# A change to a kernel

A Trainium2 kernel in Tile for eight cores. Each change is traced through the code before it is run; then its result is given, and at the end why.

## The inputs

From the reference program:

~~~python
D_MODEL = 1024
BATCH = 1
SEQ = 1024
DEPTH = 1
N_META = 16
CHUNK = 64
PAD_FRONT = CHUNK - N_META
N_BRANCH = 3
BRANCH_WIDTH = D_MODEL
NORM_EPS = 1e-6
DT_MIN = 0.001
DT_MAX = 0.1
SSD_HEAD_DIM = 64
SSD_HEADS = BRANCH_WIDTH // SSD_HEAD_DIM
SSD_WIDTH = SSD_HEADS * SSD_HEAD_DIM
SSD_GROUPS = 2
SSD_STATE = 128
SSD_CONV = 4
SSD_XBC = SSD_WIDTH + 2 * SSD_GROUPS * SSD_STATE
SC_WIDTH = BRANCH_WIDTH
SC_CONV = 3
DN_HEAD_DIM = 128
DN_HEADS = BRANCH_WIDTH // DN_HEAD_DIM
DN_WIDTH = DN_HEADS * DN_HEAD_DIM
DN_CONV = 4
IN_SIZES = (
    SSD_WIDTH,
    SSD_XBC,
    SSD_HEADS,
    SC_WIDTH,
    SC_WIDTH,
    SC_WIDTH,
    SC_WIDTH,
    3 * DN_WIDTH,
    DN_WIDTH,
    DN_HEADS,
    DN_HEADS,
    N_BRANCH * D_MODEL,
)
IN_WIDTH = sum(IN_SIZES)
kernel_name = "hybrid_ssd_shortconv_gdn_block"
_first_inputs = setup_float32
_narrow_inputs = setup_float32
~~~

The reference program's inputs, by name, type and shape, before any split over the cores:

~~~text
x: bfloat16 [1, 1024, 1024]
meta_tokens: bfloat16 [16, 1024]
norm_pre: bfloat16 [1, 1024]
norm_post: bfloat16 [1, 1024]
w_in: bfloat16 [1, 1024, 13856]
ssd_conv_w: bfloat16 [1, 4, 1536]
ssd_conv_b: bfloat16 [1, 1536]
ssd_dt_bias: bfloat16 [1, 16]
ssd_a_log: bfloat16 [1, 16]
ssd_d: bfloat16 [1, 16]
ssd_norm: bfloat16 [1, 1024]
sc_conv_w: bfloat16 [1, 3, 1024]
dn_conv_w: bfloat16 [1, 4, 3072]
dn_dt_bias: bfloat16 [1, 8]
dn_a_log: bfloat16 [1, 8]
dn_norm: bfloat16 [1, 128]
w_branch: bfloat16 [1, 3, 1024, 1024]
w_out: bfloat16 [1, 1024, 1024]
~~~

## The kernel

This version passes the check below. Parts that the changes do not touch are left out, as marked.

~~~python
import ml_dtypes
import numpy as np
from concourse import bass, mybir
F32 = mybir.dt.float32
BF = mybir.dt.bfloat16
ACT = mybir.ActivationFunctionType
OP = mybir.AluOpType
GROUPS = [list(range(8))]
C = 104
NC_ = 5
PT = C * NC_
OWN = PT // 8
OH = OWN + 3
HB = 4 * OWN
D = 1024
EPS = 1e-6
NCH = 2 * NC_
LEVELS = [1, 2, 4, 8, 16, 32, 64]
OFF = dict(z=0, x=1024, B=2048, C=2304, dt=2560, scb=2576, scc=3600, sch=4624, scg=5648,
           q=6672, k=7696, v=8720, dnz=9744, b=10768, a=10776, gate=10784)
def input_shard_spec():
    return {}
# ... lines 23 to 28 left out
        same = (s // (2 * b)) == (l // (2 * b))
# ... lines 30 to 37 left out
def kernel(tc, ins, outs):
# ... lines 39 to 47 left out
    t_flag = nc.inline_tensor(np.broadcast_to(np.stack([np.arange(8) == 0, np.arange(8) != 0], 1)
                                              .astype(np.float32)[:, None, :], (8, 128, 2)).copy(), name="c_flag")
    pid = nc.sync.partition_id()
    w_in = ins["w_in"]
    x_d = ins["x"][0]
    out_d = outs[0][0]
    with tc.sbuf_pool(name="big", bufs=1) as big, tc.sbuf_pool(name="cst", bufs=1) as cst, \
            tc.sbuf_pool(name="wk", bufs=2) as wk, \
            tc.psum_pool(name="psA", bufs=1) as psA, tc.psum_pool(name="psG", bufs=4) as psG:
        def ctile(shape, dt, name):
            return cst.tile(shape, dt, name=name)
        def pg(shape, dt=F32):
            return psG.tile(shape, dt, name="g", tag="g")
        XG, WB0, WB1, WB2, WO, SM = 16384, 33024, 49408, 65792, 82176, 98560
        def btile(shape, dt, name, off):
            return big.tile(shape, dt, name=name, offset=off)
        xo = [ctile([OH, D], BF, f"xo{p}") for p in range(2)]
        xa = btile([16, D], BF, "xa", WO)
        mt = btile([16, D], BF, "mt", WO + 2048)
        flag = ctile([128, 2], F32, "flag")
        gpre = ctile([128, 8], BF, "gpre")
        ident = ctile([128, 128], BF, "ident")
        warm = ctile([16, 2], F32, "warm")
        nc.vector.memset(warm[:, 0:1], 0.0)
        nc.scalar.activation(warm[:, 1:2], warm[:, 0:1], ACT.Tanh)
        pida = nc.scalar.partition_id()
        nc.scalar.dma_start(out=flag[:], in_=t_flag[bass.ds(pida, 1), :, :].rearrange("a p f -> p (a f)"))
        nc.sync.dma_start(out=xa[:], in_=x_d[bass.ds(((pid + 7) % 8) * OWN + OWN - 16, 16), :])
        nc.sync.dma_start(out=xo[0][16:32, :], in_=x_d[bass.ds(pid * OWN, 16), :])
        nc.sync.dma_start(out=xo[0][32:OWN, :], in_=x_d[bass.ds(pid * OWN + 16, OWN - 32), :])
        nc.sync.dma_start(out=xo[0][OWN:OH, :], in_=x_d[bass.ds(((pid + 7) % 8) * OWN + OWN - 19, 3), :])
        nc.sync.dma_start(out=xo[1][0:OWN, :], in_=x_d[bass.ds(pid * OWN + PT - 16, OWN), :])
        nc.sync.dma_start(out=xo[1][OWN:OH, :], in_=x_d[bass.ds(pid * OWN + PT - 19, 3), :])
        nc.gpsimd.dma_start(out=mt[:], in_=ins["meta_tokens"][:, :])
        nc.gpsimd.dma_start(out=ident[:], in_=t_ident[:, :])
        nc.gpsimd.dma_start(out=gpre[:], in_=ins["norm_pre"][0].rearrange("(k p) -> p k", p=128))
        dnw = ctile([128, 1], BF, "dnw")
        snw = ctile([128, 8], BF, "snw")
        wt = {}
        wg2 = ctile([128, 8, 128], BF, "w_g2")
        slots = {nm: 2048 * i for i, nm in enumerate(("k", "q", "v", "x", "scc", "sch", "dnz", "z"))}
        slots.update({nm: 2048 * i for i, nm in enumerate(("scb", "scg", "g0", "g1"))})
        def load_w(nm, col, after=None):
            wt[nm] = wg2 if nm == "g2" else btile([128, 8, 128], BF, f"w_{nm}", slots[nm])
            if after is not None:
                nc.vector.tensor_copy(wt[nm][:, 0, 0:1], after)
            nc.sync.dma_start(out=wt[nm][:], in_=w_in[0, :, bass.ds(col, 128)].rearrange("(k p) c -> p k c", p=128))
        wbc = btile([128, 8, 512], BF, "wbc", WB2)
        wsr = btile([128, 8, 32], BF, "wsr", WB2 + 14592)
        cwb = btile([5, 4, 128], BF, "cwb", WO + 12288)
        nc.scalar.dma_start(out=wsr[:, :, 0:16],
                            in_=w_in[0, :, OFF["dt"]:OFF["dt"] + 16].rearrange("(k p) c -> p k c", p=128))
        nc.scalar.dma_start(out=wsr[:, :, 16:32],
                            in_=w_in[0, :, OFF["b"]:OFF["b"] + 16].rearrange("(k p) c -> p k c", p=128))
        nc.scalar.dma_start(out=cwb[0:4, :, :], in_=ins["ssd_conv_w"][0, :, 1024:1536].rearrange("k (n c) -> k n c", n=4))
        nc.scalar.dma_start(out=cwb[4:5, :, :], in_=ins["ssd_conv_b"][0:1, 1024:1536].rearrange("k (n c) -> k n c", n=4))
        cwr = btile([5, 5, 128], BF, "cwr", WO + 10240)
        nc.vector.memset(cwr[:], 0.0)
        CW = ("q", "k", "v", "x", "s")
        nc.sync.dma_start(out=cwr[0:4, 0:3, :],
                          in_=ins["dn_conv_w"][0].rearrange("k (g r c) -> k g r c", g=3, r=8)[:, :, bass.ds(pid, 1), :]
                          .rearrange("k g r c -> k (g r) c"))
        load_w("k", pid * 128 + OFF["k"])
        nc.sync.dma_start(out=cwr[0:4, 3, :], in_=ins["ssd_conv_w"][0, :, bass.ds(pid * 128, 128)])
        nc.sync.dma_start(out=cwr[4:5, 3, :], in_=ins["ssd_conv_b"][0:1, bass.ds(pid * 128, 128)])
        nc.sync.dma_start(out=cwr[0:3, 4, :], in_=ins["sc_conv_w"][0, :, bass.ds(pid * 128, 128)])
        load_w("q", pid * 128 + OFF["q"])
        onesf = ctile([C, 128], F32, "onesf")
        nc.vector.memset(onesf[:], 1.0)
        ones = ctile([128, HB], BF, "ones")
        nc.vector.memset(ones[:], 1.0)
        onesb = ones[:, 0:128]
        mhalf = ctile([128, 1, 16], F32, "mhalf")
        nc.gpsimd.memset(mhalf[:], -0.5)
        R96 = ctile([96, C], BF, "R96")
        nc.gpsimd.memset(R96[:], 0.0)
        nc.vector.tensor_scalar(mt[:], mt[:], flag[0:16, 0:1], None, OP.mult)
        nc.vector.tensor_scalar(xa[:], xa[:], flag[0:16, 1:2], None, OP.mult)
        nc.vector.tensor_tensor(xo[0][0:16, :], mt[:], xa[:], OP.add)
        xg = [btile([128, 8, 8, OWN], BF, f"xg{p}", XG + 8320 * p) for p in range(2)]
        xs = [ctile([128, 8, OWN], BF, f"xs{p}") for p in range(2)]
        r_in = {(nm, p): ctile([128, 8, n * OWN], BF, f"r_{nm}{p}")
                for nm, n in (("gs", 4), ("ssd", 1), ("dn", 1)) for p in range(2)}
        lanes = list(r_in)
        kq = ctile([128, 2, 2 * PT], BF, "kq")
        post = {"k": kq[:, 0, :], "q": kq[:, 1, :]}
        for nm in ("v", "x", "B", "C"):
            post[nm] = ctile([128, 2 * PT], BF, f"p_{nm}")[:]
        rsm = ctile([OWN, 8, 2, 4], F32, "rsm")
        def pview(nm, p):
            return post[nm][:, p * PT:(p + 1) * PT].rearrange("p (r t) -> p r t", r=8)
        blk = tc.collective(replica_groups=GROUPS,
                            shared_outs=[xg[0][:], xg[1][:]] + [t[:] for t in r_in.values()] + [rsm[:]]
                            + [pview(nm, p) for nm in ("B", "C") for p in range(2)], sems=14)
        cc = blk.__enter__()
        xc, ptx = [], []
        def gather(p):
            cc.remote_dma_broadcast_einops(xg[p][:].rearrange("p r k t -> p r (k t)"),
                                           xs[p][:].rearrange("p k t -> p (k t)"),
                                           remote_sem=cc.sems[p], repeat="R p c -> S p R c")
            cc.wait_inc(cc.sems[p], 16, acquire=[xg[p][:]])
        gpf = ctile([128, 8], F32, "gpf")
        nc.vector.tensor_scalar(gpf[:], gpre[:], flag[:, 1:2], None, OP.mult)
        for p in range(2):
            xn = btile([OH, D], BF, f"xn{p}", WO + 4096 + 2048 * p)
            ss = wk.tile([OH, 1], F32, name="ssx", tag="ssx")
            nc.scalar.activation(xn[:], xo[p][:], ACT.Square, accum_out=ss[:])
            nc.vector.tensor_scalar(ss[:], ss[:], 1.0 / D, EPS, OP.mult, OP.add)
            rs = wk.tile([OH, 1], F32, name="rsx", tag="rsx")
            nc.gpsimd.tensor_tensor(rs[:], ss[:], mhalf[0:OH, 0, 0:1], OP.pow)
            nc.vector.tensor_scalar(xn[:], xo[p][:], rs[:], None, OP.mult)
            pt = pg([128, 8, OH], BF)
            ptx.append(pt)
            for k in range(8):
                nc.tensor.transpose(pt[:, k, :], xn[:, 128 * k:128 * k + 128], ident[0:OH, 0:OH])
            nc.vector.tensor_tensor(xs[p][:], pt[:, :, 0:OWN],
                                    gpre[:].unsqueeze(2).to_broadcast([128, 8, OWN]), OP.mult)
            if p == 0:
                gather(0)
            t = btile([128, 8, OH], BF, f"xc{p}", WB2 + 12416 + 1088 * p)
            nc.vector.tensor_copy(t[:, :, 3:OH], xs[p][:])
            nc.vector.tensor_tensor(t[:, :, 0:3], pt[:, :, OWN:OH],
                                    (gpf if p == 0 else gpre)[:].unsqueeze(2).to_broadcast([128, 8, 3]), OP.mult)
            xc.append(t)
        pss = pg([OWN, 2, 32])
        for p in range(2):
            for k in range(8):
                nc.tensor.matmul(pss[:, p, :], lhsT=xs[p][:, k, :], rhs=wsr[:, k, :], start=k == 0, stop=k == 7,
                                 skip_group_check=True)
        sS = ctile([OWN, 8, 2, 4], F32, "sS")
        for p in range(2):
            nc.vector.tensor_copy(sS[:, :, p, 0:2], pss[:, p, 0:16].rearrange("p (s i) -> p s i", i=2))
        nc.vector.tensor_copy(sS[:, :, :, 2], pss[:, :, 24:32].rearrange("p q s -> p s q"))
        nc.vector.tensor_copy(sS[:, :, :, 3], pss[:, :, 16:24].rearrange("p q s -> p s q"))
        inc = cc.remote_dma_broadcast_einops(rsm[:].rearrange("p r q i -> p r (q i)"), sS[:].rearrange("p s q i -> p (s q i)"),
                                             remote_sem=cc.sems[10], rearrange="R p (S i) -> S p R i")
        cc.wait_inc(cc.sems[10], inc, acquire=[rsm[:]])
        gather(1)
        identf = ctile([128, 128], F32, "identf")
        nc.vector.tensor_copy(identf[:, 0:1], xs[1][:, 0, 0:1])
        nc.sync.dma_start(out=identf[:], in_=t_identf[:, :])
        load_w("v", pid * 128 + OFF["v"], xs[1][:, 0, 0:1])
        nc.vector.tensor_copy(wbc[:, 0:8:4, 0], xs[1][:, 0, 0:2])
        for hf in range(2):
            nc.sync.dma_start(out=wbc[:, 4 * hf:4 * hf + 4, :],
                              in_=w_in[0, 512 * hf:512 * hf + 512, OFF["B"]:OFF["B"] + 512]
                              .rearrange("(k p) c -> p k c", p=128))
        cwbf = ctile([128, 4, 8], F32, "cwbf")
        pcb = pg([128, 4, 8], BF)
        for n in range(4):
            nc.tensor.transpose(pcb[:, n, 0:5], cwb[:, n, :], ident[0:5, 0:5])
        nc.scalar.activation(cwbf[:, :, 0:5], pcb[:, :, 0:5], ACT.Copy, scale=0.5)
        dgb = btile([128, 4, 5, 128], BF, "dgb", WO)
        for n in range(4):
            for k in range(5):
                if n < 2:
                    nc.scalar.activation(dgb[:, n, k, :], ident[:], ACT.Copy, scale=cwbf[:, n, k:k + 1])
        def own_bc(p):
            ps = pg([128, 4, OH])
            for n in range(4):
                for k in range(8):
                    nc.tensor.matmul(ps[:, n, :], lhsT=wbc[:, k, 128 * n:128 * n + 128], rhs=xc[p][:, k, :],
                                     start=k == 0, stop=k == 7, skip_group_check=True)
            hb_ = btile([128, 4, OH], BF, f"bch{p}", WB2 + 15104)
            nc.scalar.activation(hb_[:], ps[:], ACT.Copy)
            def second():
                pc = pg([128, 4, OWN])
                for n in range(4):
                    for k in range(5):
                        nc.tensor.matmul(pc[:, n, :], lhsT=dgb[:, n, k, :], rhs=hb_[:, n, k:k + OWN] if k < 4 else ones[:, 0:OWN],
                                         start=k == 0, stop=k == 4, skip_group_check=True)
                th = btile([128, 4, OWN], BF, f"bct{p}", WB2 + 15648)
                nc.scalar.activation(th[:], pc[:], ACT.Tanh)
                inc = 0
                for i, nm in enumerate(("B", "C")):
                    snd = btile([128, 2, 4, OWN], BF, f"s{nm}{p}", WB2 + 8192 + 1056 * (2 * p + i))
                    for q in range(2):
                        nc.vector.scalar_tensor_tensor(snd[:, q], th[:, 2 * i + q, :].unsqueeze(1).to_broadcast([128, 4, OWN]),
                                                       1.0, pc[:, 2 * i + q, :].unsqueeze(1).to_broadcast([128, 4, OWN]),
                                                       OP.add, OP.mult)
                    inc += cc.remote_dma_broadcast_einops(pview(nm, p), snd[:].rearrange("p a b t -> p (a b t)"),
                                                          remote_sem=cc.sems[8 + p], rearrange="R p (S t) -> S p R t")
                cc.wait_inc(cc.sems[8 + p], inc, acquire=[pview(nm, p) for nm in ("B", "C")])
            return second
# ... lines 232 to 234 left out
        def diag(names):
            n0, n1 = 0, len(names)
            pcw = pg([128, 5, 8], BF)
            for n in range(n0, n1):
                nc.tensor.transpose(pcw[:, n, 0:5], cwr[:, n, :], ident[0:5, 0:5])
            nc.vector.tensor_scalar(cwf[:, n0:n1, 0:5], pcw[:, n0:n1, 0:5], 0.5, None, OP.mult)
            for nm in names:
                n = CW.index(nm)
                kk = taps[nm]
                t = ctile([128, kk, 128], BF, f"dg_{nm}")
                for k in range(kk):
                    nc.vector.tensor_scalar(t[:, k, :], ident[:], cwf[:, n, k:k + 1], None, OP.mult)
                dg[nm] = t
        diag(("k", "q", "v", "x", "s"))
        for n in range(2, 4):
            for k in range(5):
                nc.vector.tensor_scalar(dgb[:, n, k, :], ident[:], cwbf[:, n, k:k + 1], None, OP.mult)
        pw = pg([128, 512])
        for i in range(10):
            nc.tensor.matmul(pw[:], lhsT=onesb, rhs=xs[0][:].rearrange("p k t -> p (k t)")[:, 0:512],
                             start=True, stop=True)
        m2 = ctile([C, 2, C], BF, "m2")
        lev = ctile([C, len(LEVELS), C], BF, "lev")
        sel = ctile([96, 30], BF, "sel")
        tri = ctile([C, C], F32, "tri")
        load_w("x", pid * 128 + OFF["x"])
        load_w("z", pid * 128 + OFF["z"])
        nc.sync.dma_start(out=tri[:], in_=t_tri[:, :])
        nc.sync.dma_start(out=sel[:], in_=t_sel[:, :])
        nc.sync.dma_start(out=m2[:], in_=t_m2[:, :, :])
        nc.sync.dma_start(out=lev[:], in_=t_lev[:, :, :])
        bias3 = ctile([128, 3], BF, "bias3")
        alog3 = ctile([128, 3], BF, "alog3")
        for t, sname, dname in ((bias3, "ssd_dt_bias", "dn_dt_bias"), (alog3, "ssd_a_log", "dn_a_log")):
            nc.sync.dma_start(out=t[:, 0:2], in_=ins[sname][0:1, bass.ds(pid * 2, 2)].to_broadcast([128, 2]))
            nc.sync.dma_start(out=t[:, 2:3], in_=ins[dname][0:1, bass.ds(pid, 1)].to_broadcast([128, 1]))
        dvec = ctile([128, 1], BF, "dvec")
        for h in range(2):
            nc.sync.dma_start(out=dvec[64 * h:64 * h + 64, :],
                              in_=ins["ssd_d"][0:1, bass.ds(pid * 2 + h, 1)].to_broadcast([64, 1]))
        nc.sync.dma_start(out=snw[:], in_=ins["ssd_norm"][0].rearrange("(r p) -> p r", p=128))
        nc.sync.dma_start(out=dnw[:], in_=ins["dn_norm"][0].rearrange("(p a) -> p a", a=1))
        for nm in ("dnz", "scc", "sch"):
            load_w(nm, pid * 128 + OFF[nm])
        wb = [None] * 3
        def load_big(nm, src, off):
            t = btile([128, 8, D], BF, nm, off)
            for hf in range(4):
                nc.gpsimd.tensor_copy(t[:, 2 * hf, 0:1], post["x"][:, 0:1])
                nc.sync.dma_start(out=t[:, 2 * hf:2 * hf + 2, :],
                                  in_=src[256 * hf:256 * hf + 256, :].rearrange("(k p) c -> p k c", p=128))
            return t
        def load_wb(n, off):
            wb[n] = load_big(f"wb{n}", ins["w_branch"][0, n], off)
        turn = [0]
        def pair(shape=(128, HB)):
            turn[0] ^= 1
            return [psA.tile(list(shape), F32, name="pa", tag=f"pa{turn[0]}{h}") for h in range(2)]
        def proj(nm, p):
            ps = pair()
            w = wt[nm]
            for k in range(8):
                for h in range(2):
                    nc.tensor.matmul(ps[h][:], lhsT=w[:, k, :], rhs=xg[p][:, 4 * h:4 * h + 4, k, :],
                                     start=k == 0, stop=k == 7)
            return ps
        hist = {}
        halo = {}
        def evac(nm, ps, fill_):
            hl = 2 if nm == "s" else 3
            t = wk.tile([128, 3 + PT], BF, name="hist", tag="hist", bufs=3)
            if nm not in halo:
                halo[nm] = ctile([128, 3], BF, f"halo_{nm}")
                nc.vector.memset(t[:, 0:hl], 0.0)
                last = True
            else:
                nc.vector.tensor_copy(t[:, 0:hl], halo[nm][:, 0:hl])
                last = False
            for h in range(2):
                fill_(t[:, hl + h * HB:hl + h * HB + HB], ps[h], h)
            if last:
                nc.vector.tensor_copy(halo[nm][:, 0:hl], t[:, PT:PT + hl])
            return t
        def conv(nm, t):
            hl = 2 if nm == "s" else 3
            ps = pair()
            kk = taps[nm]
            for k in range(kk):
                for h in range(2):
                    nc.tensor.matmul(ps[h][:], lhsT=dg[nm][:, k, :], rhs=t[:, h * HB + k:h * HB + k + HB] if k <= hl else ones[:],
                                     start=k == 0, stop=k == kk - 1)
            return ps
        def silu(o, ps, scale):
            th = wk.tile([128, HB], BF, name="th", tag="th", bufs=3)
            nc.scalar.activation(th[:], ps[:], ACT.Tanh, scale=scale)
            nc.vector.scalar_tensor_tensor(o, th[:], 1.0, ps[:], OP.add, OP.mult)
        def convproj(nm, p):
            ps = proj(nm, p)
            hs = evac(nm, ps, lambda o, q, h: nc.scalar.activation(o, q[:], ACT.Copy))
            def second():
                pc = conv(nm, hs)
                for h in range(2):
                    t0 = p * PT + h * HB
                    silu(post[nm][:, t0:t0 + HB], pc[h], 1.0)
            return second
        zz = {}
        def zproj(nm, p):
            ps = proj(nm, p)
            zz[nm] = wk.tile([128, PT], BF, name=f"zz_{nm}", tag=f"zz_{nm}", bufs=1)
            for h in range(2):
                silu(zz[nm][:, h * HB:h * HB + HB], ps[h], 0.5)
        yb = {nm: [ctile([128, PT], BF, f"y_{nm}{p}") for p in range(2)] for nm in ("ssd", "dn")}
        gs = [None, None]
        def newgs(p):
            gs[p] = wk.tile([128, 8, 4, OWN], BF, name="gs", tag="gs", bufs=1)
        def gates(n, p):
            ps = proj(f"g{n}", p)
            for h in range(2):
                nc.scalar.activation(gs[p][:, 4 * h:4 * h + 4, n, :], ps[h][:].rearrange("p (r t) -> p r t", t=OWN),
                                     ACT.Tanh, scale=0.5)
        def scproj(p):
            csb, bsb, hs = [], [], []
            def scc():
                ps = proj("scc", p)
                for h in range(2):
                    t = wk.tile([128, HB], BF, name="csb", tag="csb")
                    nc.scalar.activation(t[:], ps[h][:], ACT.Copy)
                    csb.append(t)
            def sch():
                ps = proj("sch", p)
                hs.append(evac("s", ps, lambda o, q, h: nc.vector.tensor_tensor(o, q[:], csb[h][:], OP.mult)))
            def scb():
                ps = proj("scb", p)
                for h in range(2):
                    t = wk.tile([128, HB], BF, name="bsb", tag="bsb")
                    nc.scalar.activation(t[:], ps[h][:], ACT.Copy)
                    bsb.append(t)
            def scs():
                pc = conv("s", hs[0])
                for h in range(2):
                    nc.vector.tensor_tensor(csb[h][:], pc[h][:], bsb[h][:], OP.mult)
            def scg():
                ps = proj("scg", p)
                for h in range(2):
                    silu(bsb[h][:], ps[h], 0.5)
                    nc.gpsimd.tensor_tensor(gs[p][:, 4 * h:4 * h + 4, 3, :],
                                            csb[h][:].rearrange("p (r t) -> p r t", t=OWN),
                                            bsb[h][:].rearrange("p (r t) -> p r t", t=OWN), OP.mult)
            return [scc, sch, scb, scs, scg]
        rkk = [ctile([C, NC_, 2], F32, f"rkk{p}") for p in range(2)]
        nrm = [ctile([C, NC_, 2], F32, f"nrm{p}") for p in range(2)]
# ... lines 386 to 390 left out
        dt2 = [ctile([C, NC_, 2], F32, f"dt2{p}") for p in range(2)]
        def prep(p):
            tl = slice(p * PT, (p + 1) * PT)
            sq = btile([128, 2, PT], BF, f"sq{p}", SM + 4160)
            nc.vector.tensor_tensor(sq[:], kq[:, :, tl], kq[:, :, tl], OP.mult)
            ps = pg([C, NC_, 2])
            for c in range(NC_):
                t0 = c * C
                for i in range(2):
                    nc.tensor.matmul(ps[:, c, i:i + 1], lhsT=sq[:, i, t0:t0 + C], rhs=onesb[:, 0:1],
                                     start=True, stop=True, skip_group_check=True)
            nc.vector.tensor_scalar(s2[p][:], ps[:], EPS, None, OP.add)
            s2f = s2[p][:].rearrange("p c i -> p (c i)")
            nc.gpsimd.tensor_tensor(rkk[p][:].rearrange("p c i -> p (c i)"), s2f, mhalf[0:C, 0, 0:10], OP.pow)
            nc.vector.tensor_tensor(nrm[p][:], s2[p][:], rkk[p][:], OP.mult)
        def prep_b(p):
            cs = slice(p * NC_, (p + 1) * NC_)
            rk = rkk[p][:, :, 0]
            nc.gpsimd.tensor_tensor(br[p][:], beta[:, cs], rk, OP.mult)
            nc.gpsimd.tensor_tensor(br2[p][:], br[p][:], rk, OP.mult)
            nc.gpsimd.tensor_tensor(ek[p][:], erem[:, cs, 2], rk, OP.mult)
            nc.vector.tensor_scalar(ec[p][:], s2[p][:, :, 1], 512.0 * EPS, None, OP.mult)
            nc.gpsimd.tensor_copy(dt2[p][:], sp[:, cs, 0:2])
        S = {}
        st = {}
        def chunk_prep(p, c):
# ... lines 417 to 423 left out
            R2 = wk.tile([C, 256], BF, name="R2", tag="R2", bufs=5)
            kd = wk.tile([C, 128], BF, name="kd", tag="kd", bufs=5)
            xc = wk.tile([C, 2, 64], BF, name="xc", tag="xc", bufs=5)
            xd = wk.tile([C, 2, 64], BF, name="xd", tag="xd", bufs=5)
            bt = wk.tile([C, 128], BF, name="bt", tag="bt", bufs=5)
# ... lines 429 to 439 left out
            ea = wk.tile([128, 3, C], BF, name="ea", tag="ea", bufs=2)
# ... lines 441 to 443 left out
            dec = wk.tile([C, 3, C], BF, name="dec", tag="dec", bufs=2)
            for i in range(3):
                nc.scalar.activation(dec[:, i, :], pb[0:C, i, :], ACT.Exp, bias=ncum[:, g, i:i + 1])
            qe = wk.tile([128, C], BF, name="qe", tag="qe", bufs=5)
            nc.gpsimd.tensor_tensor(qe[:], post["q"][:, tl], ea[:, 2, :], OP.mult)
            ce = wk.tile([128, 2, C], BF, name="ce", tag="ce", bufs=5)
            nc.gpsimd.tensor_tensor(ce[:], post["C"][:, tl].unsqueeze(1).to_broadcast([128, 2, C]), ea[:, 0:2, :], OP.mult)
            dm = wk.tile([C, C], BF, name="dm", tag="dm", bufs=2)
# ... lines 452 to 455 left out
            LT = wk.tile([C, C], BF, name="LT", tag="LT", bufs=5)
            QK = wk.tile([C, C], BF, name="QK", tag="QK", bufs=5)
            nc.vector.scalar_tensor_tensor(LT[:], pk[:, 0, :], br2[p][:, c:c + 1], dm[:], OP.mult, OP.mult)
            nc.vector.scalar_tensor_tensor(QK[:], pk[:, 1, :], rkk[p][:, c, 0:1], dec[:, 2, :], OP.mult, OP.mult)
            ml = wk.tile([C, 2, C], BF, name="ml", tag="ml", bufs=5)
            nc.vector.tensor_tensor(ml[:], dec[:, 0:2, :], pk[:, 2, :].unsqueeze(1).to_broadcast([C, 2, C]), OP.mult)
            d.update(R2=R2, kd=kd, xc=xc, xd=xd, bt=bt, qe=qe, ce=ce, LT=LT, QK=QK, ml=ml)
        def inverse(batches):
            X = [None] * len(batches)
            XT = [None] * len(batches)
            idc = ident[0:C, 0:C]
            for i, b in enumerate(LEVELS):
                lastl = i == len(LEVELS) - 1
                T = []
                for q, gs_ in enumerate(batches):
# ... lines 471 to 477 left out
                    t = wk.tile([C, n, C], BF, name="T", tag="T", bufs=3)
                    nc.vector.tensor_tensor(t[:], pT[:], lev[:, i, :].unsqueeze(1).to_broadcast([C, n, C]), OP.mult)
                    T.append(t)
                for q, gs_ in enumerate(batches):
# ... lines 482 to 487 left out
                    if X[q] is not None and not lastl:
# ... lines 489 to 492 left out
                        Xn = wk.tile([C, n, C], BF, name="X", tag="X", bufs=4)
                        nc.vector.tensor_copy(Xn[:], pX[:])
                    XTn = wk.tile([C, n, C], BF, name="XT", tag="XT", bufs=4)
# ... lines 496 to 501 left out
        def gdn_a(p, c):
# ... lines 503 to 511 left out
            GT = wk.tile([128, 128], BF, name="GT", tag="GT", bufs=5)
            nc.scalar.activation(GT[:], pgp[:, 0:128], ACT.Copy)
            PTt = wk.tile([128, C], BF, name="PTt", tag="PTt", bufs=5)
            nc.vector.tensor_tensor(PTt[:], pgp[:, 128:128 + C], d["qe"][:], OP.add)
            d.update(GT=GT, PTt=PTt)
        def gdn_b(p, c):
# ... lines 518 to 530 left out
            Sb = wk.tile([128, 128], BF, name="Sb", tag="Sb", bufs=3)
            Sf = wk.tile([128, 128], F32, name="Sf", tag="Sf", bufs=3)
# ... lines 533 to 539 left out
            on = wk.tile([C, 128], BF, name="on", tag="on")
            ss = wk.tile([C, 1], F32, name="sso", tag="sso", bufs=4)
            nc.scalar.activation(on[:], po[:], ACT.Square, accum_out=ss[:])
            nc.gpsimd.tensor_scalar(ss[:], ss[:], 4.0 / 128, ec[p][:, c:c + 1], OP.mult, OP.add)
            f = wk.tile([C, 1], F32, name="fo", tag="fo", bufs=4)
# ... lines 545 to 547 left out
        def gdn_c(p, c):
            d = st[p * NC_ + c]
            pt = pg([128, C], BF)
            nc.tensor.transpose(pt[:], d["on"][:], ident[0:C, 0:C])
            nc.vector.scalar_tensor_tensor(yb["dn"][p][:, c * C:c * C + C], pt[:], dnh[:],
                                           zz["dnz"][:, c * C:c * C + C], OP.mult, OP.mult)
        def chunk_ssd(p, c):
# ... lines 555 to 566 left out
            if g < NCH - 1:
# ... lines 568 to 570 left out
                hf = wk.tile([128, 128], F32, name="hf", tag="hf", bufs=3)
                hb = wk.tile([128, 128], BF, name="hb", tag="hb", bufs=3)
# ... lines 573 to 581 left out
            yv = wk.tile([128, C], BF, name="yv", tag="yv")
            nc.vector.scalar_tensor_tensor(yv[:], post["x"][:, t0:t0 + C], dvf[:], py[:], OP.mult, OP.add)
            nc.vector.tensor_tensor(yb["ssd"][p][:, c * C:c * C + C], yv[:], zz["z"][:, c * C:c * C + C], OP.mult)
        def a2a(nm, p):
            src = gs[p][:].rearrange("p s n t -> p (s n t)") if nm == "gs" else yb[nm][p][:]
            n = 4 if nm == "gs" else 1
            o, sem = r_in[nm, p], cc.sems[2 + lanes.index((nm, p))]
            inc = cc.remote_dma_broadcast_einops(o[:], src, remote_sem=sem, rearrange="R p (S t) -> S p R t")
            cc.wait_inc(sem, inc, acquire=[o[:]])
            return o[:].rearrange("p r (n t) -> p r n t", n=n)
        def ssd_norm(r4):
            r = r4[:, :, 0, :]
            q = wk.tile([128, 8, OWN], BF, name="sqs", tag="sqs", bufs=1)
# ... lines 595 to 599 left out
            v = wk.tile([OWN, 2], F32, name="rsv", tag="rsv", bufs=1)
            nc.vector.tensor_scalar(v[:], ps[:], 1.0 / 512, 4.0 * EPS, OP.mult, OP.add)
            rs = wk.tile([OWN, 2], F32, name="rss", tag="rss", bufs=1)
            nc.gpsimd.tensor_tensor(rs[:], v[:], mhalf[0:OWN, 0, 0:2], OP.pow)
            o = wk.tile([128, 8, OWN], BF, name="yns", tag="yns", bufs=1)
            nc.vector.tensor_tensor(o[:], r, snw[:].unsqueeze(2).to_broadcast([128, 8, OWN]), OP.mult)
            rd = wk.tile([OWN, 2, OWN], F32, name="rd", tag="rd", bufs=1)
# ... lines 607 to 615 left out
        def branch(n, p, y, gr, acc):
            if n == 2:
                o = btile([128, 8, OWN], BF, f"mg{p}", SM + 6208)
            else:
                o = acc if acc is not None else btile([128, 8, OWN], F32, f"acc{p}", SM + 4096)
            pss = pair((128, 4, OWN))
            for mh in range(2):
                ps = pss[mh]
                for m in range(4):
                    mm = 4 * mh + m
                    for r in range(8):
                        nc.tensor.matmul(ps[:, m, :], lhsT=wb[n][:, r, mm * 128:mm * 128 + 128], rhs=y[:, r, :],
                                         start=m == 0 and r == 0, stop=r == 7, skip_group_check=True)
                ms = slice(4 * mh, 4 * mh + 4)
                if acc is None:
                    nc.vector.scalar_tensor_tensor(o[:, ms, :], gr[:, ms, n, :], 1.0, ps[:], OP.add, OP.mult)
                else:
                    tmp = wk.tile([128, 4, OWN], F32, name="btmp", tag="btmp", bufs=1)
                    nc.vector.scalar_tensor_tensor(tmp[:], gr[:, ms, n, :], 1.0, ps[:], OP.add, OP.mult)
                    nc.vector.tensor_tensor(o[:, ms, :], tmp[:], acc[:, ms, :], OP.add)
            return o
        def final(p, merged, nq):
            res = btile([OWN, D], BF, f"res{p}", (SM, WB1)[p])
            ssf = wk.tile([OWN, 2], F32, name="ssf", tag="ssf")
            pos = pair((OWN, 512))
            for mh in range(2):
                for hf in range(2):
                    for m in range(4 * mh, 4 * mh + 4):
                        nc.tensor.matmul(pos[hf][:], lhsT=merged[:, m, :], rhs=wo[0][:, m, 512 * hf:512 * hf + 512],
                                         start=m == 0, stop=m == 7)
            for hf in range(2):
                junk = btile([OWN, 512], BF, f"junk{p}{hf}", SM + 2048 + 1024 * hf)
                nc.scalar.activation(junk[:], pos[hf][:], ACT.Square, scale=float(D) ** -0.5, accum_out=ssf[:, hf:hf + 1])
            s1 = wk.tile([OWN, 1], F32, name="s1", tag="s1")
            nc.vector.tensor_scalar(s1[:], ssf[:, 0:1], ssf[:, 1:2], 4.0 * EPS, OP.add, OP.add)
            rs = wk.tile([OWN, 1], F32, name="rsf", tag="rsf")
            nc.gpsimd.tensor_tensor(rs[:], s1[:], mhalf[0:OWN, 0, 0:1], OP.pow)
            w = D // nq
            for q in range(nq):
                cs = slice(w * q, w * q + w)
                c0 = (w * q) % 512
                tmp = btile([OWN, w], BF, f"rtmp{p}{q}", SM + 2048 + 2 * w * q)
                nc.vector.scalar_tensor_tensor(tmp[:], pos[w * q // 512][:, c0:c0 + w], rs[:], npost[0:OWN, cs],
                                               OP.mult, OP.mult)
                nc.vector.tensor_tensor(res[:, cs], tmp[:], xo[p][0:OWN, cs], OP.add)
            return res
        def send_out(co, s0, p, res, o):
            nq = len(o)
            w = D // nq
            for q in range(nq):
                inc = co.remote_dma_broadcast_einops(o[q][:], res[:, w * q:w * q + w], remote_sem=co.sems[s0 + q],
                                                     repeat="R p c -> S p R c")
                co.wait_inc(co.sems[s0 + q], inc, acquire=[o[q][:]])
            for q in range(nq):
                cs = slice(w * q, w * q + w)
                if p == 0:
                    nc.sync.dma_start(out=out_d[0:OWN - 16, cs], in_=o[q][16:OWN, 0, :])
                    nc.sync.dma_start(out=out_d[OWN - 16:PT - 16, cs].rearrange("(r t) d -> t r d", t=OWN),
                                      in_=o[q][:, 1:8, :])
                else:
                    nc.sync.dma_start(out=out_d[PT - 16:2 * PT - 16, cs].rearrange("(r t) d -> t r d", t=OWN),
                                      in_=o[q][:])
        class Filler:
            def __init__(self):
                self.items, self.pending = [], None
            def step(self, n=1):
                for _ in range(n):
                    nxt = self.items.pop(0)() if self.items else None
                    if self.pending is not None:
                        self.pending()
                    self.pending = nxt
            def flush(self):
                while self.items or self.pending is not None:
                    self.step()
        fill = Filler()
        def cp(nm, p):
            return lambda: convproj(nm, p)
        def zp(nm, p):
            return lambda: zproj(nm, p)
        raw = ctile([C, NCH, 4], F32, "raw")
        pst = pg([C, NCH, 4])
        def small(p):
            smr = btile([4, 2, HB], F32, f"smr{p}", SM + 2080 * p)
            pss = pair((4, 4, OWN))
            for h in range(2):
                for r in range(4):
                    nc.tensor.transpose(pss[h][:, r, :], rsm[:, 4 * h + r, p, :], identf[0:OWN, 0:OWN])
                nc.scalar.activation(smr[:, h, :], pss[h][:].rearrange("p r t -> p (r t)"), ACT.Copy)
            sm = smr[:].rearrange("p h t -> p (h t)")
            def second():
                for c in range(NC_):
                    nc.tensor.transpose(pst[:, p * NC_ + c, :], sm[:, c * C:c * C + C], identf[0:4, 0:4])
            return second
        t1 = ctile([C, NCH, 3], F32, "t1")
# ... lines 710 to 726 left out
        def chain_a():
            nc.vector.tensor_copy(raw[:], pst[:])
            nc.vector.tensor_tensor(t1[:], raw[:, :, 0:3], bias3[0:C, :].unsqueeze(1).to_broadcast([C, NCH, 3]), OP.add)
            nc.vector.scalar_tensor_tensor(ab[:], t1[:], -1.0, t1[:], OP.mult, OP.max)
            nc.scalar.activation(beta[:], raw[:, :, 3], ACT.Tanh, scale=0.5)
            nc.vector.tensor_scalar(beta[:], beta[:], 0.5, 0.5, OP.mult, OP.add)
            nc.scalar.activation(ab[:], ab[:], ACT.Exp, scale=-1.0)
            nc.vector.scalar_tensor_tensor(nea[0:C, :], raw[:, 0, 0:3], 0.0, alog3[0:C, :], OP.mult, OP.add)
            nc.scalar.activation(nea[0:C, :], nea[0:C, :], ACT.Exp)
            nc.scalar.activation(ab[:], ab[:], ACT.Ln, bias=1.0)
            nc.vector.scalar_tensor_tensor(sp[:], t1[:], 0.0, ab[:], OP.max, OP.add)
            nc.vector.scalar_tensor_tensor(da[:], sp[:], -1.0, nea[0:C, :].unsqueeze(1).to_broadcast([C, NCH, 3]),
                                           OP.mult, OP.mult)
        def chain_b():
            psc = pg([128, 2, 32])
            nc.tensor.matmul(psc[0:C, 0, 0:30], lhsT=tri[:], rhs=daf, start=True, stop=True)
            nc.tensor.matmul(psc[:, 1, 0:30], lhsT=onesf[:], rhs=daf, start=True, stop=True)
            nc.vector.tensor_copy(cumf, psc[0:C, 0, 0:30])
            nc.vector.tensor_copy(totf, psc[:, 1, 0:30])
            nc.vector.tensor_scalar(ncum[:], cum[:], -1.0, None, OP.mult)
            nc.scalar.activation(etot[:], tot[:], ACT.Exp)
            nc.vector.tensor_tensor(erem[:], tot[0:C], cum[:], OP.subtract)
            nc.scalar.activation(erem[:], erem[:], ACT.Exp)
            nc.scalar.activation(necg[:], cum[:, :, 2], ACT.Exp)
            nc.vector.tensor_scalar(necg[:], necg[:], -1.0, None, OP.mult)
        def chain_c():
            psr = pg([32, C])
            nc.tensor.transpose(psr[0:30, :], cumf, identf[0:C, 0:C])
            nc.vector.tensor_copy(R96[0:30, :], psr[0:30, :])
            nc.vector.tensor_tensor(r1[:], psr[0:30, :], R96[0:30, :], OP.subtract)
            nc.vector.tensor_copy(R96[32:62, :], r1[:])
            nc.vector.tensor_copy(lo[:], r1[:])
            nc.vector.tensor_tensor(r2[:], r1[:], lo[:], OP.subtract)
            nc.vector.tensor_copy(R96[64:94, :], r2[:])
        def vecs():
            nc.vector.scalar_tensor_tensor(dnh[:], post["x"][:, 0:1], 0.0, dnw[:], OP.mult, OP.add)
            nc.vector.scalar_tensor_tensor(dvf[:], post["x"][:, 0:1], 0.0, dvec[:], OP.mult, OP.add)
        dnh = ctile([128, 1], F32, "dnh")
        dvf = ctile([128, 1], F32, "dvf")
        fill.items += [cp("k", 0), cp("q", 0), cp("v", 0), lambda: small(0), lambda: small(1), lambda: prep(0), cp("x", 0),
                       lambda: chain_a(), lambda: own_bc(0), zp("z", 0), lambda: chain_b(), zp("dnz", 0), lambda: chain_c(), lambda: vecs()]
        fill.step(14)
        def recurrence(p):
            if p == 0:
                for c in range(NC_):
                    chunk_prep(p, c)
                    yield
            for i, _ in enumerate(inverse([[p * NC_ + c for c in (0, 1, 2)], [p * NC_ + c for c in (3, 4)]])):
                if 1 <= i <= NC_:
                    chunk_ssd(p, i - 1)
                yield
            rec["ssd", p] = a2a("ssd", p)
            for c in range(NC_):
                gdn_a(p, c)
                yield
            for c in range(NC_):
                gdn_b(p, c)
                if c > 0:
                    gdn_c(p, c - 1)
                yield
                if p == 0:
                    chunk_prep(1, c)
                    yield
            gdn_c(p, NC_ - 1)
            rec["dn", p] = a2a("dn", p)
        def reload(names):
            for nm in names:
                load_w(nm, pid * 128 + (OFF["gate"] + int(nm[1]) * D if nm[0] == "g" else OFF[nm]))
        def run(gen, plan):
            for i, _ in enumerate(gen):
                fill.step(plan[i])
        rec = {}
        prep_b(0)
        gt = [[lambda n=n, p=p: gates(n, p) for n in range(3)] for p in range(2)]
        fill.items += [cp("k", 1), cp("q", 1), cp("v", 1), lambda: prep(1), cp("x", 1), lambda: own_bc(1), lambda: prep_b(1), lambda: load_rest(),
                       lambda: reload(("scb", "scg", "g0", "g1", "g2")), lambda: newgs(0)] + scproj(0) + gt[0] + [lambda: send_gs(0)]
        npost = ctile([128, D], BF, "npost")
        nc.gpsimd.tensor_copy(npost[:, 0:1], post["x"][:, 0:1])
        nc.sync.dma_start(out=npost[:], in_=ins["norm_post"][0:1, :].to_broadcast([128, D]))
        load_wb(1, WB1)
        load_wb(0, WB0)
        wo = []
        def load_rest():
            load_wb(2, WB2)
            wo.append(load_big("wo", ins["w_out"][0], WO))
        def send_gs(p):
            rec["gs", p] = a2a("gs", p)
        mg = [None, None]
        ysn = [None, None]
        def norm_ssd(p):
            ysn[p] = ssd_norm(rec["ssd", p])
        def mix(n, p):
            gr = rec["gs", p]
            y = ysn[p] if n == 0 else gr[:, :, 3, :] if n == 1 else rec["dn", p][:, :, 0, :]
            mg[p] = branch(n, p, y, gr, mg[p])
        run(recurrence(0), [1] * 27)
        fill.items += [zp("z", 1), zp("dnz", 1)]
        fill.items += [lambda: newgs(1)] + scproj(1) + [lambda: norm_ssd(0)] + gt[1] + [
            lambda: send_gs(1), lambda: mix(1, 0), lambda: mix(0, 0), lambda: norm_ssd(1), lambda: mix(2, 0)]
        run(recurrence(1), [1] * 7 + [1] * 5 + [1, 1, 1, 1, 1])
        fill.flush()
        blk.__exit__(None, None, None)
        og = [[btile([OWN, 8, 1024], BF, "og0", 0)],
              [btile([OWN, 8, 256], BF, f"og1{q}", 16384 + 4096 * q) for q in range(4)]]
        with tc.collective(replica_groups=GROUPS, shared_outs=[t[:] for o in og for t in o], sems=5) as co:
            res0 = final(0, mg[0], 2)
            send_out(co, 0, 0, res0, og[0])
            mix(1, 1)
            mix(0, 1)
            mix(2, 1)
            res1 = final(1, mg[1], 4)
            send_out(co, 1, 1, res1, og[1])
~~~

## The check

Each version is built for the chip and then run in the instruction-level simulator with its race detector on. The run must end, and the outputs must be finite and agree with the reference within bounds. A version can fail by a data race, a semaphore race, a deadlock, NaN or inf, wrong values, a read of memory that it has not written, or a refusal by the build. The simulator fills memory that was never written with NaN and refuses most reads of bytes that still belong to an earlier tile. Tile gives a tile its slot at its first write; tiles of one tag take their slots in the order in which the code first writes them, while other ready work may be reordered; a deadlock over slots is found when the kernel is built. The race detector takes semaphore waits and drains, with what follows from them, as order. Queue order serves between TensorE's matmuls and transposes, except in the row-tile case below; on another engine it does not order a compute instruction's write after an earlier compute instruction's read, whatever the distance. It also counts as data races, when nothing orders them, two engines on one PSUM bank and 32-partition quadrant, reads included; two matmuls from different row tiles of one tiling mode into one bank and quadrant; and two Pool instructions in which different Q7 cores both read or both write the same 16 partitions, the cores being counted from each operand's start partition. A wait on an engine's compute instruction covers its earlier compute instructions. Most reads of SBUF or PSUM bytes last written under another tensor's name are refused, padding included.

## Change 1, to the kernel above

~~~diff
--- before.py
+++ after.py
@@ -62,8 +62,8 @@
         def btile(shape, dt, name, off):
             return big.tile(shape, dt, name=name, offset=off)
         xo = [ctile([OH, D], BF, f"xo{p}") for p in range(2)]
-        xa = btile([16, D], BF, "xa", WO)
-        mt = btile([16, D], BF, "mt", WO + 2048)
+        xa = btile([19, D], BF, "xa", WO)
+        mt = btile([19, D], BF, "mt", WO + 2048)
         flag = ctile([128, 2], F32, "flag")
         gpre = ctile([128, 8], BF, "gpre")
         ident = ctile([128, 128], BF, "ident")
@@ -72,13 +72,11 @@
         nc.scalar.activation(warm[:, 1:2], warm[:, 0:1], ACT.Tanh)
         pida = nc.scalar.partition_id()
         nc.scalar.dma_start(out=flag[:], in_=t_flag[bass.ds(pida, 1), :, :].rearrange("a p f -> p (a f)"))
-        nc.sync.dma_start(out=xa[:], in_=x_d[bass.ds(((pid + 7) % 8) * OWN + OWN - 16, 16), :])
-        nc.sync.dma_start(out=xo[0][16:32, :], in_=x_d[bass.ds(pid * OWN, 16), :])
-        nc.sync.dma_start(out=xo[0][32:OWN, :], in_=x_d[bass.ds(pid * OWN + 16, OWN - 32), :])
-        nc.sync.dma_start(out=xo[0][OWN:OH, :], in_=x_d[bass.ds(((pid + 7) % 8) * OWN + OWN - 19, 3), :])
-        nc.sync.dma_start(out=xo[1][0:OWN, :], in_=x_d[bass.ds(pid * OWN + PT - 16, OWN), :])
-        nc.sync.dma_start(out=xo[1][OWN:OH, :], in_=x_d[bass.ds(pid * OWN + PT - 19, 3), :])
-        nc.gpsimd.dma_start(out=mt[:], in_=ins["meta_tokens"][:, :])
+        nc.sync.dma_start(out=xa[:], in_=x_d[bass.ds(((pid + 7) % 8) * OWN + OWN - 19, 19), :])
+        nc.sync.dma_start(out=xo[0][19:OH, :], in_=x_d[bass.ds(pid * OWN, OH - 19), :])
+        nc.sync.dma_start(out=xo[1][:], in_=x_d[bass.ds(pid * OWN + PT - 19, OH), :])
+        nc.vector.memset(mt[:], 0.0)
+        nc.gpsimd.dma_start(out=mt[3:19, :], in_=ins["meta_tokens"][:, :])
         nc.gpsimd.dma_start(out=ident[:], in_=t_ident[:, :])
         nc.gpsimd.dma_start(out=gpre[:], in_=ins["norm_pre"][0].rearrange("(k p) -> p k", p=128))
         dnw = ctile([128, 1], BF, "dnw")
@@ -95,23 +93,24 @@
         wbc = btile([128, 8, 512], BF, "wbc", WB2)
         wsr = btile([128, 8, 32], BF, "wsr", WB2 + 14592)
         cwb = btile([5, 4, 128], BF, "cwb", WO + 12288)
+        load_w("k", pid * 128 + OFF["k"])
+        load_w("q", pid * 128 + OFF["q"])
+        load_w("v", pid * 128 + OFF["v"])
+        cwr = btile([5, 5, 128], BF, "cwr", WO + 10240)
+        nc.vector.memset(cwr[:], 0.0)
+        CW = ("q", "k", "v", "x", "s")
+        nc.scalar.dma_start(out=cwr[0:4, 0:3, :],
+                          in_=ins["dn_conv_w"][0].rearrange("k (g r c) -> k g r c", g=3, r=8)[:, :, bass.ds(pida, 1), :]
+                          .rearrange("k g r c -> k (g r) c"))
+        nc.scalar.dma_start(out=cwr[0:4, 3, :], in_=ins["ssd_conv_w"][0, :, bass.ds(pida * 128, 128)])
+        nc.scalar.dma_start(out=cwr[4:5, 3, :], in_=ins["ssd_conv_b"][0:1, bass.ds(pida * 128, 128)])
+        nc.scalar.dma_start(out=cwr[0:3, 4, :], in_=ins["sc_conv_w"][0, :, bass.ds(pida * 128, 128)])
         nc.scalar.dma_start(out=wsr[:, :, 0:16],
                             in_=w_in[0, :, OFF["dt"]:OFF["dt"] + 16].rearrange("(k p) c -> p k c", p=128))
         nc.scalar.dma_start(out=wsr[:, :, 16:32],
                             in_=w_in[0, :, OFF["b"]:OFF["b"] + 16].rearrange("(k p) c -> p k c", p=128))
         nc.scalar.dma_start(out=cwb[0:4, :, :], in_=ins["ssd_conv_w"][0, :, 1024:1536].rearrange("k (n c) -> k n c", n=4))
         nc.scalar.dma_start(out=cwb[4:5, :, :], in_=ins["ssd_conv_b"][0:1, 1024:1536].rearrange("k (n c) -> k n c", n=4))
-        cwr = btile([5, 5, 128], BF, "cwr", WO + 10240)
-        nc.vector.memset(cwr[:], 0.0)
-        CW = ("q", "k", "v", "x", "s")
-        nc.sync.dma_start(out=cwr[0:4, 0:3, :],
-                          in_=ins["dn_conv_w"][0].rearrange("k (g r c) -> k g r c", g=3, r=8)[:, :, bass.ds(pid, 1), :]
-                          .rearrange("k g r c -> k (g r) c"))
-        load_w("k", pid * 128 + OFF["k"])
-        nc.sync.dma_start(out=cwr[0:4, 3, :], in_=ins["ssd_conv_w"][0, :, bass.ds(pid * 128, 128)])
-        nc.sync.dma_start(out=cwr[4:5, 3, :], in_=ins["ssd_conv_b"][0:1, bass.ds(pid * 128, 128)])
-        nc.sync.dma_start(out=cwr[0:3, 4, :], in_=ins["sc_conv_w"][0, :, bass.ds(pid * 128, 128)])
-        load_w("q", pid * 128 + OFF["q"])
         onesf = ctile([C, 128], F32, "onesf")
         nc.vector.memset(onesf[:], 1.0)
         ones = ctile([128, HB], BF, "ones")
@@ -121,9 +120,9 @@
         nc.gpsimd.memset(mhalf[:], -0.5)
         R96 = ctile([96, C], BF, "R96")
         nc.gpsimd.memset(R96[:], 0.0)
-        nc.vector.tensor_scalar(mt[:], mt[:], flag[0:16, 0:1], None, OP.mult)
-        nc.vector.tensor_scalar(xa[:], xa[:], flag[0:16, 1:2], None, OP.mult)
-        nc.vector.tensor_tensor(xo[0][0:16, :], mt[:], xa[:], OP.add)
+        nc.vector.tensor_scalar(mt[:], mt[:], flag[0:19, 0:1], None, OP.mult)
+        nc.vector.tensor_scalar(xa[:], xa[:], flag[0:19, 1:2], None, OP.mult)
+        nc.vector.tensor_tensor(xo[0][0:19, :], mt[:], xa[:], OP.add)
         xg = [btile([128, 8, 8, OWN], BF, f"xg{p}", XG + 8320 * p) for p in range(2)]
         xs = [ctile([128, 8, OWN], BF, f"xs{p}") for p in range(2)]
         r_in = {(nm, p): ctile([128, 8, n * OWN], BF, f"r_{nm}{p}")
@@ -146,8 +145,6 @@
                                            xs[p][:].rearrange("p k t -> p (k t)"),
                                            remote_sem=cc.sems[p], repeat="R p c -> S p R c")
             cc.wait_inc(cc.sems[p], 16, acquire=[xg[p][:]])
-        gpf = ctile([128, 8], F32, "gpf")
-        nc.vector.tensor_scalar(gpf[:], gpre[:], flag[:, 1:2], None, OP.mult)
         for p in range(2):
             xn = btile([OH, D], BF, f"xn{p}", WO + 4096 + 2048 * p)
             ss = wk.tile([OH, 1], F32, name="ssx", tag="ssx")
@@ -160,14 +157,13 @@
             ptx.append(pt)
             for k in range(8):
                 nc.tensor.transpose(pt[:, k, :], xn[:, 128 * k:128 * k + 128], ident[0:OH, 0:OH])
-            nc.vector.tensor_tensor(xs[p][:], pt[:, :, 0:OWN],
+            nc.vector.tensor_tensor(xs[p][:], pt[:, :, 3:OH],
                                     gpre[:].unsqueeze(2).to_broadcast([128, 8, OWN]), OP.mult)
             if p == 0:
                 gather(0)
             t = btile([128, 8, OH], BF, f"xc{p}", WB2 + 12416 + 1088 * p)
             nc.vector.tensor_copy(t[:, :, 3:OH], xs[p][:])
-            nc.vector.tensor_tensor(t[:, :, 0:3], pt[:, :, OWN:OH],
-                                    (gpf if p == 0 else gpre)[:].unsqueeze(2).to_broadcast([128, 8, 3]), OP.mult)
+            nc.vector.tensor_tensor(t[:, :, 0:3], pt[:, :, 0:3], gpre[:].unsqueeze(2).to_broadcast([128, 8, 3]), OP.mult)
             xc.append(t)
         pss = pg([OWN, 2, 32])
         for p in range(2):
@@ -184,9 +180,7 @@
         cc.wait_inc(cc.sems[10], inc, acquire=[rsm[:]])
         gather(1)
         identf = ctile([128, 128], F32, "identf")
-        nc.vector.tensor_copy(identf[:, 0:1], xs[1][:, 0, 0:1])
         nc.sync.dma_start(out=identf[:], in_=t_identf[:, :])
-        load_w("v", pid * 128 + OFF["v"], xs[1][:, 0, 0:1])
         nc.vector.tensor_copy(wbc[:, 0:8:4, 0], xs[1][:, 0, 0:2])
         for hf in range(2):
             nc.sync.dma_start(out=wbc[:, 4 * hf:4 * hf + 4, :],
@@ -250,7 +244,7 @@
             for k in range(5):
                 nc.vector.tensor_scalar(dgb[:, n, k, :], ident[:], cwbf[:, n, k:k + 1], None, OP.mult)
         pw = pg([128, 512])
-        for i in range(10):
+        for i in range(6):
             nc.tensor.matmul(pw[:], lhsT=onesb, rhs=xs[0][:].rearrange("p k t -> p (k t)")[:, 0:512],
                              start=True, stop=True)
         m2 = ctile([C, 2, C], BF, "m2")
@@ -798,8 +792,12 @@
         rec = {}
         prep_b(0)
         gt = [[lambda n=n, p=p: gates(n, p) for n in range(3)] for p in range(2)]
-        fill.items += [cp("k", 1), cp("q", 1), cp("v", 1), lambda: prep(1), cp("x", 1), lambda: own_bc(1), lambda: prep_b(1), lambda: load_rest(),
-                       lambda: reload(("scb", "scg", "g0", "g1", "g2")), lambda: newgs(0)] + scproj(0) + gt[0] + [lambda: send_gs(0)]
+        def misc():
+            prep_b(1)
+            load_rest()
+            reload(("scb", "scg", "g0", "g1", "g2"))
+            newgs(0)
+        sc0, sc1 = scproj(0), scproj(1)
         npost = ctile([128, D], BF, "npost")
         nc.gpsimd.tensor_copy(npost[:, 0:1], post["x"][:, 0:1])
         nc.sync.dma_start(out=npost[:], in_=ins["norm_post"][0:1, :].to_broadcast([128, D]))
@@ -809,6 +807,9 @@
         def load_rest():
             load_wb(2, WB2)
             wo.append(load_big("wo", ins["w_out"][0], WO))
+            nc.sync.dma_start(out=xo[0][0:16, :], in_=x_d[bass.ds(((pid + 7) % 8) * OWN + OWN - 16, 16), :])
+            nc.sync.dma_start(out=xo[0][16:OWN, :], in_=x_d[bass.ds(pid * OWN, OWN - 16), :])
+            nc.sync.dma_start(out=xo[1][0:OWN, :], in_=x_d[bass.ds(pid * OWN + PT - 16, OWN), :])
         def send_gs(p):
             rec["gs", p] = a2a("gs", p)
         mg = [None, None]
@@ -819,20 +820,25 @@
             gr = rec["gs", p]
             y = ysn[p] if n == 0 else gr[:, :, 3, :] if n == 1 else rec["dn", p][:, :, 0, :]
             mg[p] = branch(n, p, y, gr, mg[p])
-        run(recurrence(0), [1] * 27)
-        fill.items += [zp("z", 1), zp("dnz", 1)]
-        fill.items += [lambda: newgs(1)] + scproj(1) + [lambda: norm_ssd(0)] + gt[1] + [
-            lambda: send_gs(1), lambda: mix(1, 0), lambda: mix(0, 0), lambda: norm_ssd(1), lambda: mix(2, 0)]
-        run(recurrence(1), [1] * 7 + [1] * 5 + [1, 1, 1, 1, 1])
+        def last_gs(p):
+            send_gs(p)
+            if p == 0:
+                newgs(1)
+        res = [None, None]
+        def fin(p, nq):
+            res[p] = final(p, mg[p], nq)
+        fill.items += [cp("k", 1), cp("q", 1), cp("v", 1), lambda: prep(1), cp("x", 1), lambda: own_bc(1), misc] + sc0 + [
+            zp("z", 1)] + gt[0] + [lambda: last_gs(0)] + sc1 + [zp("dnz", 1)] + gt[1] + [
+            lambda: send_gs(1), lambda: norm_ssd(0), lambda: mix(1, 0), lambda: mix(0, 0), lambda: norm_ssd(1), lambda: mix(1, 1),
+            lambda: mix(2, 0), lambda: fin(0, 2), lambda: mix(0, 1)]
+        run(recurrence(0), [1] * 5 + [1] * 7 + [1, 0, 0, 1, 0] + [1, 0] * 5)
+        run(recurrence(1), [1] * 7 + [1] * 5 + [1] * 5)
         fill.flush()
         blk.__exit__(None, None, None)
         og = [[btile([OWN, 8, 1024], BF, "og0", 0)],
               [btile([OWN, 8, 256], BF, f"og1{q}", 16384 + 4096 * q) for q in range(4)]]
         with tc.collective(replica_groups=GROUPS, shared_outs=[t[:] for o in og for t in o], sems=5) as co:
-            res0 = final(0, mg[0], 2)
-            send_out(co, 0, 0, res0, og[0])
-            mix(1, 1)
-            mix(0, 1)
+            send_out(co, 0, 0, res[0], og[0])
             mix(2, 1)
-            res1 = final(1, mg[1], 4)
-            send_out(co, 1, 1, res1, og[1])
+            fin(1, 4)
+            send_out(co, 1, 1, res[1], og[1])
~~~

### Trace

1. The hunks, in order.
- `xa`, `mt` grow to 19 rows. They stay at WO and WO+2048, 2048 bytes each.
- `xo` loads: halo rows move from 65:68 to 0:3, `mt` is memset, and meta tokens go to `mt[3:19]`.
- `k`, `q`, `v` weights load first; `cwr` DMAs move to the scalar queue with `pida`.
- The flag multiply covers 19 rows; `gpf` is removed.
- `xs` reads `pt[:, :, 3:OH]`, the halo reads `pt[:, :, 0:3]`.
- The `identf` pre-write and the gated `v` load go; warm matmuls drop from 10 to 6.
- `misc` joins `prep_b(1)`, `load_rest`, `reload`, `newgs(0)`.
- `load_rest` reloads `xo`.
- Filler order changes: `mix(1,1)` precedes `mix(2,0)`, and `fin(0,2)` and `mix(0,1)` move into the first collective. New plans.

2. Input rows. OWN=65, OH=68, PT=520. Local row 3+t is padded token pid·65+t, hence x row pid·65+t−16. Row 19 is t=16, x row pid·65, and 49 rows reach row 67. `xa` starts at pid·65−19 for pid≥1; for pid 0 it is 501..519, in bounds. `xo[1][:]` starts at pid·65+501; for pid 7 it ends at 455+501+68=1024, exactly SEQ. All are in bounds.

3. Could core 0's halo be non-zero now that `gpf` is gone? On core 0, `flag[...,1]` is 0, so `xa` becomes 0. Rows 0:3 of `mt` are zero from the memset, so `xo[0][0:3]` is zero. Their `rs` is 1e-6^−0.5 = 1000, and 0·1000 = 0. `tensor_tensor(xo[0][0:19, :], mt[:], xa[:], OP.add)` closes it. On other cores `mt` is multiplied by 0 and `xa` by 1.

4. PSUM read offset: `pt[:, :, 3:OH]` in bf16 starts 6 bytes into a row. The Trainium skill's SBUF page asks only for a start at a multiple of the element size, measured good for VectorE reads of PSUM, so 6 is legal.

5. Weights and taps. `v` is at byte 4096 of the big pool, with no earlier holder; `cwr` spans WO+10240 to WO+11520, clear of `xn1` (ends WO+8192) and `cwb` (WO+12288). `pida` is set on the scalar engine before its use. `identf` has a full DMA write before its transposes, so its removed one-column write leaves no unwritten byte. These close.

6. Residual. `final` reads `xo[p][0:OWN]`, which needs the unshifted layout. `load_rest` writes rows 0:16 and 16:65 of `xo[0]`, and 0:65 of `xo[1]`, under the same names, traced before `fin`. Core 0's first 16 rows hold unrelated x rows, but `out_d[0:OWN - 16, cs]` takes `o[q][16:OWN, 0, :]`, so they are dropped. Values close.

7. `acc0` and `acc1` share SM+4096. `mix(1,1)` first writes `acc1` before the code reaches `mix(2,0)`, the last reader of `acc0`. Is that a cycle? `acc1` must await the release of `acc0`, hence the evacuation in `mix(2,0)`. `pair()` alternates tags, so `mix(2,0)` uses the set that `mix(1,1)` does not hold. `btmp` is not used by `mix(1,1)`, where `acc is None`. `mix(2,0)` needs `rec["dn", 0]` and `wb2`, neither depending on `mix(1,1)`. Its vector work may therefore be reordered ahead. `fin(0,2)` then takes the PSUM set of `mix(1,1)`. No cycle from this pair alone.

8. The `gs` tag has one slot. `last_gs(0)` sends `gs[0]` before `newgs(1)`, and `sc1` looks up `gs[1]` when called. Creating both `scproj` lists early allocates nothing. This closes.

9. Filler timing around `misc`. `step` does `nxt = self.items.pop(0)()` first, then `self.pending()`. Trips in `run(recurrence(0), ...)`:
- trip 0: `convproj("k",1)`, its second half left pending;
- trip 4: `convproj("x",1)`, pending its second half;
- trip 5: `own_bc(1)` first half runs and writes `bch1`; then x's second half runs; pending becomes `own_bc(1)`'s `second`;
- trip 6: `misc()` runs in full, and only then `second`.
Before the change, trip 6 was `prep_b(1)`, after which `second` ran, and `load_rest` came on a later trip. The order of `load_rest` and `second` is now reversed.

10. Addresses. `load_wb(2, WB2)` makes `wb2`, 8·1024·2 = 16384 bytes at WB2..WB2+16384. `second` reads `bch1` at WB2+15104 (4·68·2 = 544 bytes), first writes `bct1` at WB2+15648 (520 bytes), and first writes `sB1`, `sC1` at WB2+8192+2112 and +3168. All of these lie inside `wb2`. `wo` at WO also covers `dgb`, which `second` reads.

11. Could the read side alone hang? `wb2`'s first write, `nc.gpsimd.tensor_copy(t[:, 2 * hf, 0:1], post["x"][:, 0:1])`, must await the release of `bch1`, whose last readers are the matmuls of `second`. Those need only `bch1`, `dgb`, `ones` and a `g` slot, so they can be reordered ahead. `wo` likewise awaits `dgb`. The read side has a way out.

12. Does the write side also have one? `bct1`, `sB1` and `sC1` are new tiles, first written in code after `wb2`. The last reader of `bch1` is the matmul n=3, k=3; k=4 uses `ones`. So `bch1` is free one matmul before `nc.scalar.activation(th[:], pc[:], ACT.Tanh)` is ready. By then `wbc`, `xc1` and the p=0 temporaries have had their last readers, so the earlier-coded pool copy can take the region for `wb2`.

13. Following that placement: `bct1` must await the release of `wb2`. The last reader of `wb2` is `mix(2, 1)`, whose `y` is `rec["dn", 1]`, sent at the end of `recurrence(1)`. That recurrence's `chunk_ssd(1, c)` is partly left out, but `chunk_prep` shows `post["C"][:, tl]` read for `ce`, and for p=1 those bytes come from the exchange of `sB1`, `sC1`. The pool slots of the chunk tiles (`bufs=5`) carry the wait on to the later work. So `wb2` release → `mix(2,1)` → recurrence 1 → `post["C"]` → `sC1` → `bct1` → `wb2` release is a cycle.

14. Is there an escape? If the tanh took `bct1` before the pool copy took `wb2`, `wb2` would wait for `bct1`, `sB1` and `sC1` and then load normally. That needs the Pool engine to be busy exactly when `bch1` is freed. `prep_b(1)` puts a few small Pool operations ahead, and `qe`/`ce` work may linger. It is possible but goes against code order. No printed line forces it.

15. Remaining places. `res0` takes SM..SM+2048 and `junk`/`rtmp` up to SM+4096, clear of `acc` and `mg`; `smr` is long finished. `mix(2,1)` and `fin(1, 4)` stay last, and `res1` at WB1 follows `mix(1,1)`. The plans have 27 and 17 entries, as before, and `flush` drains the rest.

16. Weighing. The input relayout, residual reload and `acc` overlap close. The ranked fault is `misc` tracing `load_rest` ahead of `own_bc(1)`'s second half, whose new tiles lie under `wb2`: a slot cycle, expected to be found when the kernel is built. The remaining chance of passing rests on the scheduler placing `bct1` first.

Verdict before the run: it deadlocks (chance of passing: 17 in 100).

### Result

The version deadlocked.

~~~text
concourse.bass_interp.DeadlockException: Deadlock detected!
Tile bct1_1324 (needed by I-1325, InstActivation from kernel.py::214) is waiting for a slot of tag 'offset=81440 bytes=544 bufs=1 align_bytes=32' of pool 'big' (bufs=1); live tiles on the bytes of that tag's free slots: wb2_1272.
Tile g_1893 (needed by I-1894, InstMatmult from kernel.py::432) is waiting for a slot of tag 'g' (without tag= or offset=, a tile's tag is its name) of pool 'psG' (bufs=4); all of that tag's slots are held by g_1303, g_1795, g_1828, g_1877.
Tile gs_1941 (needed by I-2334, InstTensorTensor from kernel.py::374) is waiting for a slot of tag 'gs' (without tag= or offset=, a tile's tag is its name) of pool 'wk' (bufs=1); all of that tag's slots are held by gs_1302.
Tile zz_dnz_2407 (needed by I-2410, InstTensorScalarPtr from kernel.py::324) is waiting for a slot of tag 'zz_dnz' (without tag= or offset=, a tile's tag is its name) of pool 'wk' (bufs=1); all of that tag's slots are held by zz_dnz_738.
Tile pa_2527 (needed by I-2529, InstMatmult from kernel.py::292) is waiting for a slot of tag 'pa10' of pool 'psA' (bufs=1); all of that tag's slots are held by pa_2389.
Tile pa_2528 (needed by I-2530, InstMatmult from kernel.py::292) is waiting for a slot of tag 'pa11' of pool 'psA' (bufs=1); all of that tag's slots are held by pa_2390.
Tile pa_2571 (needed by I-2573, InstMatmult from kernel.py::292) is waiting for a slot of tag 'pa00' of pool 'psA' (bufs=1); all of that tag's slots are held by pa_2464.
Tile pa_2572 (needed by I-2574, InstMatmult from kernel.py::292) is waiting for a slot of tag 'pa01' of pool 'psA' (bufs=1); all of that tag's slots are held by pa_2465.
If the tiles on a line above must be live at the same time, raise bufs= for their tag or give some of them another tag.
If tiles on the same bytes must be live at the same time, give one of them other bytes, for example with offset= or a larger ring window.
[cut]
~~~

## Trying a fix

Steps 9 to 13 found this fault: `bct1_1324`, needed by I-1325 at offset 81440 (WB2+15648) for 544 bytes, waits on live `wb2_1272`. The `g`, `gs`, `zz_dnz` and `pa` lines likely follow; the message is cut. Repair: defer `load_rest` past `own_bc(1)`'s second half.

~~~diff
--- before.py
+++ after.py
@@ -795,7 +795,9 @@
         def misc():
             prep_b(1)
-            load_rest()
-            reload(("scb", "scg", "g0", "g1", "g2"))
-            newgs(0)
+            def second():
+                load_rest()
+                reload(("scb", "scg", "g0", "g1", "g2"))
+                newgs(0)
+            return second
         sc0, sc1 = scproj(0), scproj(1)
         npost = ctile([128, D], BF, "npost")
~~~

Trip 6 now traces `prep_b(1)` and then `own_bc(1)`'s second half; the loads follow `scc` on trip 7. `bct1`, `sB1` and `sC1` thus precede `wb2`, and `dgb` is read before `wo`. `scb` and `scg` come later, so their weights and `gs[0]` exist in time. The remaining risk is a hidden slot cycle around `acc1` before `mix(2, 0)`, or in left-out lines; the printed tags leave a way out. Chance of passing: 80 in 100.

The patched version passed the check.

The run confirms that tracing the loads after `own_bc(1)`'s second half ends the deadlock; the patched version was not run on a chip. The patch cures the fault. It gives up part of the `misc` merge: all but `prep_b(1)` now follows `scc` on trip 7. `reload` and `newgs(0)` moved too, and no run shows that they had to. The printed code shows no second place to mend.

## Why change 1 failed

The rule, shown by code and message: a tile placed on live bytes waits for the release of the tile first written there in code order. The passing kernel was protected because trip 6 held only `prep_b(1)`, so `second` ran before `load_rest` was called on trip 7.

Step 13's cycle stands, but not by the slots that it names; one of its carriers is the `ea` tag. `ce` of `chunk_prep(1, c)` reads `post["C"]` and also `ea`, which has two slots. The third chunk's `ea` and `qe`, and with them `gdn_a(1, 2)`, wait for the first chunk's `ce`. The link from `gdn_a` to the `on` tile that `gdn_c` reads runs through lines of `gdn_b` that are left out. In this kernel `cc.wait_inc` runs nothing itself, but reads of the buffers in `acquire=` wait for the count.

On a chip. The build stops while the instructions are being ordered, so no program exists and nothing reaches a chip.

The trace in hindsight. The forecast before the run was right. Step 9 decided it, with step 10 giving the bytes and step 13 the cycle. The recounts hold: `bch1` ends at 80896 + 544 = 81440, where `bct1` begins, and the plans have 27 and 17 entries.

Step 14's escape, on which step 16 rests its remaining chance, does not exist. Tile keeps the first writes of overlapping placed tiles in program order, so the tanh could not take `bct1` ahead of `wb2`, however busy the Pool engine was. Step 12's detailed route to that, through the last matmul on `bch1`, fits the message, which does not show the order. Step 13's link by "pool slots of the chunk tiles (`bufs=5`)" is false: the p = 1 tiles are the last of those tags, so nothing waits behind them. The `acc` overlap of step 7 and the early `scproj` of step 8 also stand in the patched version, which passed.

To carry over. When items of a filler that runs the next item before the pending second half are merged or moved, check whether a load over shared offsets is now traced before the pending half first writes its own tiles there. If the load's last reader depends on that half, the slots can form a cycle.
